# A change to a kernel

A Trainium2 kernel in Tile. Each change is traced through the code before it is run; then its result is given, and at the end why.

## The inputs

From the reference program:

~~~python
D_MODEL = 1024
BATCH = 1
SEQ = 512
DEPTH = 2
HEAD_DIM = 64
N_HEADS = 16
D_MIX = N_HEADS * HEAD_DIM
N_HEADS_A = 8
N_KV_A = 2
WINDOW = 128
N_HEADS_B = 4
MOBA_BLOCK = 256
MOBA_TOPK = 3
N_HEADS_C = 4
C_KV_LATENT = 128
N_IDX_HEADS = 4
IDX_DIM = 64
DSA_TOPK = 256
D_FF = 2816
N_BUCKETS = 32
MAX_DISTANCE = 128
RMS_EPS = 1e-6
Q_BLOCK = 128
A_Q = N_HEADS_A * HEAD_DIM
A_KV = N_KV_A * HEAD_DIM
B_QKV = N_HEADS_B * HEAD_DIM
C_Q = N_HEADS_C * HEAD_DIM
C_QIDX = N_IDX_HEADS * IDX_DIM
COL_SIZES = (A_Q, A_KV, A_KV, B_QKV, B_QKV, B_QKV, C_Q, C_KV_LATENT, C_QIDX, IDX_DIM, N_IDX_HEADS)
D_IN = A_Q + 2 * A_KV + 3 * B_QKV + C_Q + C_KV_LATENT + C_QIDX + IDX_DIM + N_IDX_HEADS
GRID_W = 64
CTX_LEN = 256
A_HEADS = 8
A_KV_HEADS = 2
A_WINDOW = 128
A_BLOCK = 128
B_HEADS = 8
NA_ROWS = 8
NA_COLS = 16
QA_W = A_HEADS * HEAD_DIM
KVA_W = A_KV_HEADS * HEAD_DIM
QKVB_W = B_HEADS * HEAD_DIM
EVEN_IN = QA_W + 2 * KVA_W + 3 * QKVB_W
EVEN_OUT = (A_HEADS + B_HEADS) * HEAD_DIM
def setup_inputs(seed=0):
    out = dict(first_inputs(seed))
    for name, value in second_inputs(seed + 1).items():
        if name != "x":
            out[name + "_2"] = value
    return out
def setup_inputs(seed=0):
    import zlib
    import numpy as np
    out = dict(_drawn_inputs(seed))
    spreads = {}
    factors = {'attn_sinks': 8.0,
     'kv_norm_c': 4.72,
     'norm_mix_2': 6.447,
     'a_q_norm_2': 8.0,
     'a_k_norm_2': 8.0,
     'a_sink_2': 8.0,
     'b_q_norm_2': 8.0,
     'b_k_norm_2': 8.0,
     'b_rpb_2': 8.0,
     'o_qa_norm_2': 8.0,
     'o_kva_norm_2': 6.425,
     'o_qn_nope_2': 8.0,
     'o_qn_rope_2': 8.0,
     'o_kn_nope_2': 8.0,
     'o_kn_rope_2': 8.0}
    for name, (base, spread) in spreads.items():
        noise = np.random.default_rng([zlib.crc32(name.encode()), seed]).standard_normal(out[name].shape)
        drawn = base * np.exp(spread * noise) if base else spread * noise
        out[name] = jnp.asarray(drawn.astype(out[name].dtype))
    for name, factor in factors.items():
        out[name] = (out[name] * factor).astype(out[name].dtype)
    return out
~~~

## The kernel

This version passes the check below. Parts that the changes do not touch are left out, as marked.

~~~python
import math
from contextlib import ExitStack, contextmanager
import numpy as np
import concourse.bass as bass
import concourse.tile as tile
from concourse import mybir
F32 = mybir.dt.float32
F32R = mybir.dt.float32r
I32 = mybir.dt.int32
AF = mybir.ActivationFunctionType
OP = mybir.AluOpType
PSUM = bass.MemoryType.PSUM
DRAM = bass.MemoryType.DRAM
D = 1024
T = 512
TC = 256
TT = T + TC
# ... lines 18 to 20 left out
LOW = -3e38
# ... lines 22 to 36 left out
CCOL = {}
# ... lines 38 to 40 left out
    CCOL[_n] = (NCST, _w)
# ... lines 42 to 67 left out
    for base, k0, nk in ((16, 8, 32), (0, 0, 24), (48, 40, 24)):
        c0 = np.clip(base + cq - 8, 0, 48)
        ck = k0 + np.arange(nk)
        ok = (ck[None, :] >= c0[:, None]) & (ck[None, :] < c0[:, None] + 16)
        ms.append(np.repeat(np.where(ok, 0.0, NEG).astype(np.float32), 8, axis=1))
# ... lines 73 to 93 left out
        self.x, self.c0, self.m, self.cond, self.name = x, c0, m, cond, name
        self.xs = self.acc = self.y = self.R = None
        self.fixed = False
    def chunk(self, d):
        return self.x[:, d, self.c0:self.c0 + self.m]
class Net:
    def __init__(self, tc, ins, out, stop=None, only2=False):
        self.tc, self.nc, self.ins, self.out, self.stop = tc, tc.nc, ins, out, stop
# ... lines 102 to 105 left out
    def mm(self, ps, lhsT, rhs, start, stop):
        self.nc.tensor.matmul(ps, lhsT, rhs, start=start, stop=stop)
# ... lines 108 to 118 left out
    def lo(self, out, x, hi):
        self.nc.vector.tensor_tensor(out, x, hi.bitcast(F32), op=OP.subtract)
    def weights(self, src, kc, m=128):
        nc = self.nc
        raw = self.wraw.tile([128, kc * m], F32, name="wraw")
        nc.sync.dma_start(raw if len(src.shape) == 2 else raw.rearrange("p (d c) -> p d c", d=src.shape[1]), src)
        hi = self.whi.tile([128, kc * m], F32R, name="whi")
        nc.scalar.copy(hi, raw)
        lo = self.wlo.tile([128, kc * m], F32R, name="wlo")
        self.lo(lo, raw, hi)
        return [(hi[:, k * m:(k + 1) * m], lo[:, k * m:(k + 1) * m]) for k in range(kc)]
    def psum(self, name="mm", n=512):
        return self.pp.tile([128, n], F32, name=name, bufs=self.banks[name])
    def tmp(self, n=512):
        return self.tp.tile([128, n], F32, name="t", bufs=self.tbufs)
    def pump(self, n=1):
        for _ in range(n):
# ... lines 136 to 144 left out
    def vec(self, name, i=0, n=1):
        c = VCOL[name] + i
        return self.vecs[:, c:c + n]
# ... lines 148 to 151 left out
        for _ in range(3):
# ... lines 153 to 157 left out
    def rstd_y(self, acc, nt, dim, tag="mm"):
        nc = self.nc
        ps = self.psum(tag)
# ... lines 161 to 167 left out
    def rstd_rows(self, y, nt, tag="mm"):
        R = self.rp.tile([128, nt * 128], F32, name="R%d" % nt)
        for j0 in range(0, nt, 4):
# ... lines 171 to 180 left out
    def consts(self, es):
        nc, tc = self.nc, self.tc
        cp = es.enter_context(tc.tile_pool(name="consts", bufs=1))
# ... lines 184 to 188 left out
        self.c_E = cp.tile([4, 128], F32R, name="E4")
        with tc.tile_pool(name="set", bufs=1, side="right", reuse_waits="tile") as sp:
# ... lines 191 to 195 left out
        self.c_ones = self.cst("ones", cp)
        self.mod = cp.tile([128, 2, 48, 2], F32, name="mod")
        self.ones = cp.tile([128, 1], F32, name="ones")
# ... lines 199 to 232 left out
        with self.tc.tile_pool(name="ps", bufs=1, space=PSUM, reuse_waits="tile") as self.pp:
            yield
    def pipeline(self, units):
        depth = max(len(u) for u in units)
        for t in range(len(units) + depth - 1):
            for k in range(depth):
# ... lines 239 to 255 stand in the diff
        for i, _ in enumerate(main):
            want = total * (i + 1) // n
            while done < want and next(fill, False) is not False:
                done += 1
            done = max(done, want)
    def push(self, d, g):
        nc = self.nc
        x = self.x[:, d, :]
        hi = self.xsp.tile([128, T], F32R, name="xs")
        nc.scalar.activation(hi, x, AF.Copy, scale=self.vecs[:, g + d:g + d + 1])
        lo = self.xsp.tile([128, T], F32R, name="xs")
# ... lines 267 to 269 left out
        sq = self.tmp()
# ... lines 271 to 278 left out
    def residual(self, d, ps, scale, g):
        self.nc.vector.scalar_tensor_tensor(self.x[:, d, :], ps, scale, self.x[:, d, :], op0=OP.mult, op1=OP.add)
        if g == "final":
# ... lines 282 to 285 left out
            else:
                sq = self.tmp()
# ... lines 288 to 294 left out
    def ffn(self, l, which, nxt, hook=None):
        nc = self.nc
        gu, dn = self.ins["gu%d" % which], self.ins["dn%d" % which]
        with ExitStack() as es:
            ap = es.enter_context(self.tc.tile_pool(name="act", bufs=20, reuse_waits="tile"))
            es.enter_context(self.psums(mm=8))
            cond = es.enter_context(self.tc.tile_pool(name="cond", bufs=1, reuse_waits="tile"))
# ... lines 302 to 361 left out
    def pv(self, o_ps, blocks, vs):
        for b, (pt, v) in enumerate(zip(blocks, vs)):
            self.mm(o_ps, pt, v, b == 0, b == len(blocks) - 1)
# ... lines 365 to 372 left out
        ps = self.psum("pt")
        for c in range(nh // 2):
            nc.tensor.transpose(ps[:, c * 128:(c + 1) * 128], o[:, c * 128:(c + 1) * 128], self.ident)
        src = ps[:, :nh * 64].rearrange("p (c q) -> p c q", q=128)
        hi, lo = dst
        nc.scalar.copy(hi[:, :, cols], src)
        nc.vector.tensor_tensor(lo[:, :, cols], src, hi[:, :, cols].bitcast(F32), op=OP.subtract)
    def mixer1(self, l, nxt):
        nc, tc = self.nc, self.tc
        win, wo = self.ins["win"], self.ins["wo"]
        with ExitStack() as es:
            ap = es.enter_context(tc.tile_pool(name="act", bufs=1, reuse_waits="tile"))
            self.op = es.enter_context(tc.tile_pool(name="mtmp", bufs=1, reuse_waits="tile"))
# ... lines 386 to 389 left out
            def proj(b, dst, scale=1.0):
# ... lines 391 to 399 left out
                if R is None:
                    wait.append((dst, p, scale))
# ... lines 402 to 414 left out
            def new(name, *shape, dt=F32, bufs=1):
                return ap.tile([128, *shape], dt, name=name, bufs=bufs)
# ... lines 417 to 512 left out
                    u["pt"] = ptb = self.op.tile([128, 512], F32, name="ptb", bufs=2)
# ... lines 514 to 652 left out
                w = self.wraw.tile([128, D], F32, name="wraw")
# ... lines 654 to 692 left out
        new = not s.fixed
# ... lines 694 to 706 left out
        for _ in range(delay):
            yield
        s.y = self.rstd_y(s.acc, s.m // 128, D)
        for _ in range(gap):
# ... lines 711 to 737 left out
        for _ in norm:
            pass
    def mlp2(self, l, sts, first, tail):
# ... lines 741 to 744 left out
        with ExitStack() as es:
            ap = es.enter_context(self.tc.tile_pool(name="act", bufs=20, reuse_waits="tile"))
# ... lines 747 to 782 left out
            def down(g):
                xss = [hidden(g, s) for s in sts]
                for d in range(8):
# ... lines 786 to 791 left out
                    if g == 3 and tail is None:
                        nc.sync.dma_start(self.out[d], sts[0].chunk(d))
            start()
            for g in range(4):
                for f in range(max(8 * g + (1 if g else 0), 2), 8 * g + 8):
                    up(f)
                if g < 3:
                    up(8 * g + 8)
                if g < 3 or tail is None:
# ... lines 801 to 809 stand in the diff
        v, y, w = self.small("hv", 16), self.small("hy", 16), self.small("hw", 16)
        v, y, w = v[:, :m], y[:, :m], w[:, :m]
        nc.vector.tensor_scalar(v, ps[:, :m], EPS, None, op0=OP.add)
        self.rsqrt(y, v, w)
        ys = self.sm.tile([128, nt, 4], F32R, name="ys%d" % nt)
        y3 = y.rearrange("p (j c) -> p j c", c=2)
        nc.vector.tensor_scalar(ys[:, :, 0:2], y3, qscale, None, op0=OP.mult)
# ... lines 817 to 828 stand in the diff
        return rows
    def cst(self, name, pool, rows=128):
        c, n = CCOL[name]
        t = pool.tile([rows, n], F32, name="c_" + name)
        self.nc.scalar.dma_start(t, self.ins["cst"][:rows, c:c + n])
        return t
    def bands(self, n):
        return [(512 * j, min(512 * j + 512, n)) for j in range((n + 511) // 512)]
    def even_mixer(self, lat, ctx, pre, xc_pool):
        nc, tc, ins = self.nc, self.tc, self.ins
# ... lines 839 to 845 stand in the diff
            def new(p, name, *shape, dt=F32, bufs=1, rows=128):
# ... lines 847 to 860 stand in the diff
                    if b in pre:
                        st["ps"] = pre[b]
                    else:
                        w = self.weights(ins["ewin"][b], 8)
                        st["ps"] = [self.psum(), self.psum()]
                        for k, _ in enumerate(self.lin(w, [lat.xs, ctx.xs], [st["ps"][0], st["ps"][1][:, :TC]])):
                            if k % 2:
# ... lines 868 to 878 stand in the diff
                            s = s.rearrange("p (r c) -> p c r", r=8)
                        nc.scalar.activation(d, s, AF.Copy, scale=gain)
                        nc.scalar.activation(sq[:, c0:c1], p[:, :c1 - c0], AF.Square)
                    st["sq"] = sq
                def stats(st):
                    st["y"] = self.head_stats(st["sq"], self.c_ones[:, 0:2], 6, qscale)
                def rows(st):
                    st["rows"] = self.head_rows(st["y"], 6)
                def final(st):
                    for c0, c1 in self.bands(TT):
                        p = self.psum()
                        r = st["rows"][:, c0:c1]
                        if colmajor and c0 == 0:
                            r = r.rearrange("p (r c) -> p c r", r=8)
# ... lines 893 to 910 stand in the diff
                            d = d.rearrange("p (c r) -> p c r", r=8)
                            s = s.rearrange("p (r c) -> p c r", r=8)
                        nc.vector.tensor_copy(d, s)
                    st["t"] = t
                return proj(b, [evac, lambda st: finish(st["t"], b)])
            def tr(out, in_):
                nc.tensor.transpose(out, in_, self.ident[:in_.shape[0], :in_.shape[0]])
            def va_t(t, b):
                for j0, k in ((0, 4), (4, 2)):
# ... lines 920 to 926 stand in the diff
                for j, s in enumerate((64, 192, 320, 512)):
                    tr(p[:, j * 128:(j + 1) * 128], t[:, s:s + 128])
                nc.scalar.copy(vb[:, 0:4, c], p.rearrange("p (a b) -> p a b", b=128))
                p = self.psum("pt")
                tr(p[:, 0:128], t[:, 640:768])
                tr(p[:64, 128:256], t[:, 0:64])
                tr(p[:64, 256:384], t[:, 448:512])
# ... lines 934 to 950 stand in the diff
                def __getitem__(job, k):
                    if k not in job.t:
                        job.t[k] = self.psum("o") if k == "o" else self.small(k)
                    return job.t[k]
            def attend(job, j, n, make, blocks, sk, fin):
                u = {}
                def s1():
                    u["s"] = s = new(wp, "s", 640, bufs=2)
                    src, mx = make(s)
                    nm = job["nm"][:, j:j + 1]
# ... lines 961 to 980 left out
                def s3():
# ... lines 982 to 984 left out
                    if fin is not None:
                        if sk is not None:
                            e = job["e"]
                            nc.vector.tensor_add(e, job["nm"], sinkp)
                            nc.scalar.activation(e, e, AF.Exp)
                            nc.vector.tensor_add(job["den"], job["den"], e)
                        nc.vector.reciprocal(job["den"], job["den"])
                        u["o"] = self.o_norm(job["o"], job["den"], 8)
                def s4():
                    p = self.psum("pt")
                    for c in range(4):
                        tr(p[:, c * 128:(c + 1) * 128], u["o"][:, c * 128:(c + 1) * 128])
                    fin(p)
                return [s1, s2, s3] + ([s4] if fin is not None else [])
            def out_a(c0):
                def f(p):
# ... lines 1001 to 1040 stand in the diff
                    job = Job()
                    for c, b in order_a:
                        j, rows = 2 * c + b, slice(64 * b, 64 * b + 64)
                        q = kq[rows, c, T + t * 128:T + (t + 1) * 128]
                        def make(s, q=q, rows=rows, c=c, job=job, j=j):
                            p = self.psum("s")
                            self.mm(p[:, :256], q, kk(rows, c), True, True)
                            mx = job["mx"][:, j:j + 1]
                            nc.vector.tensor_reduce(out=mx, in_=p[:, :256], op=OP.max, axis=mybir.AxisListType.X)
                            return p[:, :256], mx
                        us.append(attend(job, j, 256, make, [(k * 128, 128, vf(k, c, b)) for k in range(2)],
# ... lines 1052 to 1063 stand in the diff
            zero = new(pb, "zero", 256)
            nc.vector.memset(zero, 0.0)
            bias = [new(pb, "bias%d" % k, 8, n) for k, n in enumerate((256, 192, 192))]
            rpb = ins["rpb"]
# ... lines 1068 to 1085 left out
                def f(p):
                    for c in range(4):
                        s = p[:, c * 128:(c + 1) * 128]
                        hi, lo = ob[c][perm_j is None]
                        if perm_j is None:
                            dh, dl = hi[:, c0:c0 + 128], lo[:, c0:c0 + 128]
                        else:
                            s = s.rearrange("p (c r) -> p r c", r=8)
                            dh, dl = [t.rearrange("p (r c) -> p r c", c=64)[:, :, 16 * perm_j:16 * perm_j + 16]
                                      for t in (hi, lo)]
                        nc.scalar.copy(dh, s)
                        nc.vector.tensor_tensor(dl, s, dh.bitcast(F32), op=OP.subtract)
# ... lines 1098 to 1109 left out
                    def make(s, q=q, rows=rows, c=c, h=h, k0=k0, k1=k1, nl=nl, kind=kind, job=job):
                        p = self.psum("s")
                        self.mm(p[:, :nl], q, kb[rows, c, k0:k1], True, True)
                        self.mm(p[:, nl:nl + 256], q, kb[rows, c, T:TT], True, True)
                        mx, mx2 = job["mx"][:, h:h + 1], job["mx2"][:, h:h + 1]
                        nc.vector.tensor_tensor_reduce(s[:, :nl], p[:, :nl], bias[kind][:, h, :], 1.0, LOW,
                                                       op0=OP.add, op1=OP.max, accum_out=mx)
                        nc.vector.tensor_tensor_reduce(s[:, nl:nl + 256], p[:, nl:nl + 256], zero, 1.0, mx,
                                                       op0=OP.add, op1=OP.max, accum_out=mx2)
                        return s[:, :nl + 256], mx2
# ... lines 1120 to 1129 left out
            def fill_b():
                for c in range(4):
                    oah.append(split())
                    for s, (hi, lo) in zip((lat, ctx), oah[-1]):
                        src = oa[:, c, :T] if s is lat else oa[:, c, T:]
# ... lines 1135 to 1148 left out
            for h in range(8):
                if h in (3, 6):
                    next(fb)
                bias_of(h)
            self.weave(self.pipeline(units_b), sum(map(len, units_b)), fb, 12)
            for _ in fb:
                pass
            self.tail = lambda d, s: (wout(d, 4), [o[s is ctx] for o in ob])
# ... lines 1157 to 1163 stand in the diff
            def new(p, name, *shape, dt=F32, bufs=1, rows=128):
                return p.tile([rows, *shape], dt, name=name, bufs=bufs)
            cq = [[new(mp, "cq%d%d" % (c, s), T, dt=F32R) for s in range(2)] for c in range(3)]
            ckv = [[new(mp, "ckv%d%d" % (c, s), TT, dt=F32R) for s in range(2)] for c in range(2)]
            kt = [[[new(mp, "kt%d%d%d" % (a, b, s), TT, dt=F32R) for s in range(2)] for b in range(2)] for a in range(2)]
            s1 = es.enter_context(ExitStack())
            tp = self.rp = pool(s1, "odt")
            self.rowp = tp
# ... lines 1172 to 1174 left out
            def proj(b, sts):
                w = self.weights(ins["owin"][b], 8)
                ps = [self.psum()[:, :s.m] for s in sts]
                for _ in self.lin(w, [s.xs for s in sts], ps):
                    pass
                return ps
            def evac(b, g, ps):
                n = sum(p.shape[1] for p in ps)
                r = raw[b] = new(tp, "raw%d" % b, n)
                sq = new(tp, "sq", n, bufs=2) if g in acc else new(tp, "acc" + g, n)
# ... lines 1185 to 1216 left out
            of_pool = right.enter_context(tc.tile_pool(name="of", bufs=1, side="right", reuse_waits="tile"))
            of = of_pool.tile([128, 8, T], F32, name="of")
            gp = right.enter_context(tc.tile_pool(name="grp", bufs=1, side="right", reuse_waits="tile"))
# ... lines 1220 to 1237 left out
                    def mm(k):
                        if k == 0:
                            st["p"] = self.psum()
                        self.mm(st["p"], ckv[k][0][:, ts], w[k][0], k == 0, False)
                        self.mm(st["p"], ckv[k][0][:, ts], w[k][1], False, False)
                        self.mm(st["p"], ckv[k][1][:, ts], w[k][0], False, k == 1)
# ... lines 1244 to 1270 left out
                    def mm(k):
                        if k == 0:
                            st["p"] = self.psum()[:, :384]
                        self.mm(st["p"], cq[k][0][:, ts], w[k][0], k == 0, False)
                        self.mm(st["p"], cq[k][0][:, ts], w[k][1], False, False)
                        self.mm(st["p"], cq[k][1][:, ts], w[k][0], False, k == 2)
# ... lines 1277 to 1359 left out
            with ExitStack() as s2:
# ... lines 1361 to 1383 left out
                    def turn(g):
                        p = self.psum()
                        for b in range(2):
                            for e in range(2):
                                nc.tensor.transpose(p[:, b * 256 + e * 128:b * 256 + e * 128 + 128],
                                                    u[e][:, (2 * g + b) * 128:(2 * g + b + 1) * 128], self.ident)
                        hi, lo = [new(tp, n, 512, dt=F32R, bufs=3) for n in ("ph", "pl")]
                        nc.scalar.copy(hi, p)
                        self.lo(lo, p, hi)
                        u["p", g] = hi, lo
                    def pv(g):
                        o = o_ps[:, ip * 256:(ip + 1) * 256]
                        for b in range(2):
                            for x in range(2):
                                self.mm(o, vhl[h // 4][:, 2 * g + b, h % 4, :], u["p", g][x][:, b * 256:(b + 1) * 256],
                                        g + b + x == 0, g + b + x == 4)
                        if g == 2:
                            r, q = slice(64 * hh, 64 * hh + 64), slice(64 - 64 * hh, 128 - 64 * hh)
                            t = new(tp, "sh", 256, bufs=2)
                            nc.scalar.copy(t[r], o[q])
                            nc.vector.tensor_add(of[r, c, ip * 256:(ip + 1) * 256], o[r], t[r])
# ... lines 1405 to 1444 left out
                prev = late = None
                for n in range(34):
                    cur = attend(n // 2, n % 2, jobs[n // 4]) if n < 32 else None
                    if n % 8 == 0 and n < 32:
                        for _ in fill:
                            pass
                        fill = chain(*[f(x) for f, x, _ in ahead[n // 8]])
                    for kind, g in (("s", 0), ("t", 0), ("o", 2), ("s", 1), ("t", 1), ("o", 0), ("t", 2), ("o", 1)):
# ... lines 1453 to 1458 left out
                        elif kind == "o" and g == 2 and late:
                            late[2](2)
                            if n % 4 == 1:
                                fill = chain(finish(n // 4 - 1, jobs[n // 4 - 1]), fill)
                        next(fill, None)
                    prev, late = cur, prev
                for _ in fill:
                    pass
            xp = pool(es, "os")
            for c in range(5, 8):
                hi, lo = [new(xp, "os%d%d" % (c, i), T, dt=F32R) for i in range(2)]
                nc.scalar.copy(hi, of[:, c, :])
                self.lo(lo, of[:, c, :], hi)
                os_.append((hi, lo))
            right.close()
        return os_
    def dump(self):
        for c in range(8):
# ... lines 1477 to 1483 stand in the diff
            self.dp = pool("scratch", 1, space=DRAM)
            self.sm = pool("sm", 4)
            self.xp = pool("x", 1)
            self.accp = pool("acc", 1, side="right", reuse_waits="tile")
            self.wraw, self.whi, self.wlo = pool("wraw", 3), pool("whi", 2), pool("wlo", 2)
            self.x = self.xp.tile([128, 8, T], F32, name="x")
            self.lat, self.ctx = Stream(self.x, 0, T, 0, "lat"), Stream(None, 0, TC, 1, "ctx")
            self.xs_stack = es.enter_context(ExitStack())
# ... lines 1492 to 1501 left out
    def prepare_ctx(self, es):
        nc, ctx = self.nc, self.ctx
        pool = es.enter_context(self.tc.tile_pool(name="ctx0", bufs=1, reuse_waits="tile"))
        ctx.x = pool.tile([128, 8, TC], F32, name="xc0")
        nc.scalar.dma_start(ctx.x, self.ins["ctxT"].rearrange("c p m -> p c m"))
        def steps():
# ... lines 1508 to 1514 left out
            while True:
                keep = self.rp, self.xsp
# ... lines 1517 to 1523 left out
    def block1(self):
        nc, tc, ins = self.nc, self.tc, self.ins
        with ExitStack() as e1:
            pool = lambda name, bufs, **k: e1.enter_context(tc.tile_pool(name=name, bufs=bufs, **k))
            eb = e1.enter_context(ExitStack())
            bt = eb.enter_context(tc.tile_pool(name="bias", bufs=1, side="right"))
# ... lines 1530 to 1539 left out
            self.rp = pool("R", 2, reuse_waits="tile")
            self.xsp = pool("xs", 16, reuse_waits="tile")
            self.tbufs = 3
            self.tp = pool("tmp", 3, reuse_waits="tile")
# ... lines 1544 to 1563 left out
    def enter2(self):
        nc, lat, ctx, ins = self.nc, self.lat, self.ctx, self.ins
        ws = [self.weights(ins["ewin"][b], 8) for b in range(2)]
        pl = [self.psum() for _ in ws]
# ... lines 1568 to 1586 left out
        lat.R = self.rstd_rows(y12, 4, "pt")
# ... lines 1588 to 1592 left out
        if not self.only2:
            R = self.rstd_rows(y, 4, "pt")
            for d in range(8):
                nc.vector.scalar_tensor_tensor(self.x[:, d, :], self.x[:, d, :], self.vec("final_norm", d), R,
                                               op0=OP.mult, op1=OP.mult)
        return {b: [pl[b], pc[b]] for b in range(2)}
    def block2(self):
        nc, tc, ins = self.nc, self.tc, self.ins
        lat, ctx = self.lat, self.ctx
        with ExitStack() as e2:
# ... lines 1603 to 1609 stand in the diff
                self.xsp = self.xsp2
                with ExitStack() as c0, self.psums(mm=8):
# ... lines 1612 to 1619 stand in the diff
                        self.square_acc(lat, d)
            self.xsp = self.xsp2
            with self.psums(mm=3, s=2, pt=2, o=1):
                with tc.tile_pool(name="R0", bufs=2, reuse_waits="tile") as self.rp:
                    pre = self.enter2()
# ... lines 1625 to 1630 stand in the diff
            self.by_stream((lat, ctx), self.tail, 0, 16, self.normalise(lat, 0, 1, 4, 4), 2)
            if self.stop == "m2_0":
                return self.dump()
            self.mlp2(0, (lat, ctx), (lat, ctx), self.normalise(lat, 1, 0, 2, 2))
            if self.stop == "mlp_0":
                return self.dump()
            with ExitStack() as eo:
                ws = [self.weights(ins["owin"][b], 8) for b in (3, 4)]
# ... lines 1639 to 1651 left out
                xp = open_(eo, "xs1")
                lat.xs = [[xp.tile([128, T], F32R, name="xs%d%d" % (d, i)) for i in range(2)] for d in range(8)]
# ... lines 1654 to 1664 left out
def layout(inputs):
    f = {k: np.asarray(v) for k, v in inputs.items()}
    a = {}
    def blocks(w):
        *b, K, M = w.shape
        w = w.reshape(*b, K // 128, 128, M // 128, 128)
        n = len(b)
        w = w.transpose(*range(n), n + 2, n + 1, n, n + 3)
        return np.ascontiguousarray(w.reshape(*b, M // 128, 128, K))
# ... lines 1674 to 1684 left out
    qa, ka, va, qb, kb, vb, qc, ckv, qi, ki, wi = [w[:, :, o[i]:o[i + 1]] for i in range(11)]
    pair = np.concatenate([np.r_[h * 64:(h + 1) * 64] for c in range(4) for h in (c, c + 4)])
# ... lines 1687 to 1710 left out
    put("o_kr", np.concatenate([gr, gr[swap], gr, gr[swap]]).reshape(128, 1))
    a["vecs"] = v
    a["cst"] = constants()
    a["ctxT"] = np.ascontiguousarray(f["ctx_2"][0].T.reshape(8, 128, TC))
    a["cond"] = np.concatenate([f["c_2"], f["c_ctx_2"][None]])
    a["ada_w"] = np.ascontiguousarray(f["ada_w_2"].transpose(0, 2, 1).reshape(2, 48, 128, D))
    a["mlp_w1"], a["mlp_w2"] = blocks(f["mlp_w1_2"]), blocks(f["mlp_w2_2"])
# ... lines 1718 to 1726 stand in the diff
    kr = w[:, 640:]
    a["owin"] = blocks(np.concatenate([w[:, :640], kr, kr[:, swap], kr, kr[:, swap]], axis=1))
    w = f["o_w_uq_2"][0].reshape(3, 128, 4, 4, 96)
    w = np.concatenate([w[..., :64].reshape(3, 128, 4, 256), w[..., 64:].reshape(3, 128, 4, 128)], axis=3)
# ... lines 1731 to 1733 left out
    a["owo"] = blocks(f["o_w_out_2"][0])
    return a
def kernel(**inputs):
# ... lines 1737 to 1740 left out
    ins = {k: nc.dram_tensor("in_" + k, v.shape, mybir.dt.from_np(v.dtype), kind="ExternalInput").ap()
# ... lines 1742 to 1747 left out
~~~

## The check

Each version is built for the chip and then run in the instruction-level simulator with its race detector on. The run must end, and the outputs must be finite and agree with the reference within bounds. A version can fail by a data race, a semaphore race, a deadlock, NaN or inf, wrong values, a read of memory that it has not written, or a refusal by the build. The simulator fills memory that was never written with NaN and refuses most reads of bytes that still belong to an earlier tile. Tile gives a tile its slot at its first write; tiles of one tag take their slots in the order in which the code first writes them, while other ready work may be reordered; a deadlock over slots is found when the kernel is built.

## Change 1, to the kernel above

~~~diff
--- before.py
+++ after.py
@@ -239,17 +239,14 @@
                 if 0 <= t - k < len(units) and k < len(units[t - k]):
                     units[t - k][k]()
                     yield
-    def pipeline2(self, units):
+    def skewed(self, units, t0, t1):
         depth = max(len(u) for u in units)
-        for t in range(len(units) + depth - 1):
-            for k in range(depth):
+        for t in range(t0, t1):
+            for k in reversed(range(depth)):
                 if 0 <= t - k < len(units) and k < len(units[t - k]):
-                    u = units[t - k]
-                    g = u[k]()
+                    g = units[t - k][k]()
                     if g is not None:
                         yield from g
-                    if k == len(u) - 1:
-                        self.fin.add(id(u))
                     yield
     def weave(self, main, n, fill, total):
         done = 0
@@ -801,9 +798,9 @@
                     down(g)
             if tail is not None:
                 self.by_stream(sts, lambda d, s: (weights(d, 3), hidden(3, s)), l, 40, tail, 2)
-    def head_stats(self, sq, ones, nt, qscale):
+    def head_stats(self, sq, ones, nt, qscale, tag="mm"):
         nc = self.nc
-        ps = self.psum()
+        ps = self.psum(tag)
         for j in range(nt):
             self.mm(ps[:, 2 * j:2 * j + 2], sq[:, j * 128:(j + 1) * 128], ones, True, True)
         m = 2 * nt
@@ -817,12 +814,12 @@
         nc.vector.scalar_tensor_tensor(ys[:, :, 2:4], y3, qscale, ys[:, :, 0:2].bitcast(F32),
                                        op0=OP.mult, op1=OP.subtract)
         return ys
-    def head_rows(self, ys, nt):
+    def head_rows(self, ys, nt, tag="mm"):
         nc = self.nc
         rows = self.rowp.tile([4, nt * 128], F32R, name="rows")
         for j0 in range(0, nt, 4):
             k = min(4, nt - j0)
-            pr = self.psum()
+            pr = self.psum(tag)
             for j in range(k):
                 nc.tensor.transpose(pr[:4, j * 128:(j + 1) * 128], ys[:, j0 + j, :].bitcast(F32), self.ident)
             nc.scalar.copy(rows[:, j0 * 128:(j0 + k) * 128], pr[:4, :k * 128])
@@ -839,7 +836,9 @@
         with ExitStack() as es:
             pool = lambda stack, name, **k: stack.enter_context(tc.tile_pool(name=name, bufs=1, reuse_waits="tile", **k))
             mp = pool(es, "ev")
-            wp = self.op = pool(es, "evtmp")
+            kept = self.dp.tile([8, 128, T], F32, name="kept")
+            for d in range(8):
+                nc.sync.dma_start(kept[d], lat.chunk(d))
             pa_stack = es.enter_context(ExitStack())
             pa = pool(pa_stack, "eva")
             self.rowp = pa_stack.enter_context(tc.tile_pool(name="rows", bufs=1, reuse_waits="tile"))
@@ -847,14 +846,15 @@
                 return p.tile([rows, *shape], dt, name=name, bufs=bufs)
             kb, qb, vb = new(mp, "kb", 4, TT), new(mp, "qb", 4, TT), new(mp, "vb", 7, 512)
             oa = new(mp, "oa", 4, TT)
-            cos, sin, perm = self.cst("cos", pa), self.cst("sin", pa), self.cst("perm", pa)
+            perm = self.cst("perm", pa)
             mask_a = self.cst("mask_a", pa)
             sink = new(pa, "sink", 8)
             nc.scalar.dma_start(sink, bass.AP(tensor=ins["a_sink"].tensor, offset=0, ap=[[0, 128], [1, 8]]))
-            sinkp = new(pa, "sinkp", 8)
-            for b in range(2):
-                nc.vector.tensor_copy(sinkp[:, b::2], sink[:, 4 * b:4 * b + 4])
-            qa, ka, va = new(pa, "qa", 4, TT), new(pa, "ka", TT), new(pa, "va", 6, 128)
+            room = self.xp.tile([128, 8, T], F32R, name="x").rearrange("p d m -> p (d m)")
+            ka = [[room[:, (2 * b + i) * TT:(2 * b + i + 1) * TT] for i in range(2)] for b in range(2)]
+            cos, sin = self.cst("cos", pa), self.cst("sin", pa)
+            va = [room[:, 4 * TT:].rearrange("p (t b d) -> p t b d", b=2, d=128), new(pa, "vac", 2, 2, 128, dt=F32R)]
+            qa = {}
             def proj(b, fin):
                 st = {}
                 def mm():
@@ -868,11 +868,12 @@
                                 yield
                     fin[0](st)
                 return [mm] + [(lambda f=f: f(st)) for f in fin[1:]]
-            def qk(b, dst, gain, qscale, rope, colmajor):
+            def qk(b, dst, gain, qscale, keep, colmajor):
                 def evac(st):
-                    sq = new(pa, "w768", TT, bufs=4)
+                    st["d"] = new(pa, "qk", TT, bufs=2) if keep else dst
+                    sq = new(pa, "w768", TT, bufs=2)
                     for (c0, c1), p in zip(self.bands(TT), st["ps"]):
-                        d = dst[:, c0:c1]
+                        d = st["d"][:, c0:c1]
                         s = p[:, :c1 - c0]
                         if colmajor and c0 == 0:
                             d = d.rearrange("p (c r) -> p c r", r=8)
@@ -893,18 +894,18 @@
                             self.mm(p[:, :c1 - c0].rearrange("p (c r) -> p c r", r=8), self.c_E, r, True, True)
                         else:
                             self.mm(p[:, :c1 - c0], self.c_E, r, True, True)
-                        nc.vector.tensor_mul(dst[:, c0:c1], dst[:, c0:c1], p[:, :c1 - c0])
+                        nc.vector.tensor_mul(st["d"][:, c0:c1], st["d"][:, c0:c1], p[:, :c1 - c0])
                 def rotate(st):
-                    p = self.psum()
-                    self.mm(p, perm, dst[:, :T], True, True)
-                    t = new(pa, "w768", TT, bufs=4)
+                    p, d = self.psum(), st["d"]
+                    self.mm(p, perm, d[:, :T], True, True)
+                    t = new(pa, "w768", TT, bufs=2)
                     nc.vector.tensor_mul(t[:, :T], p, sin)
-                    nc.vector.tensor_mul(dst[:, :T], dst[:, :T], cos)
-                    nc.vector.tensor_add(dst[:, :T], dst[:, :T], t[:, :T])
-                return proj(b, [evac, stats, rows, final] + ([rotate] if rope else []))
+                    nc.vector.tensor_mul(d[:, :T], d[:, :T], cos)
+                    nc.vector.tensor_add(d[:, :T], d[:, :T], t[:, :T])
+                return proj(b, [evac, stats, rows, final] + ([rotate, lambda st: dst(st["d"])] if keep else []))
             def vproj(b, finish):
                 def evac(st):
-                    t = new(pa, "w768", TT, bufs=4)
+                    t = new(pa, "w768", TT, bufs=2)
                     for (c0, c1), p in zip(self.bands(TT), st["ps"]):
                         d, s = t[:, c0:c1], p[:, :c1 - c0]
                         if finish is not va_t and c0 == 0:
@@ -920,7 +921,25 @@
                     p = self.psum("pt")
                     for j in range(k):
                         tr(p[:, j * 128:(j + 1) * 128], t[:, (j0 + j) * 128:(j0 + j + 1) * 128])
-                    nc.scalar.copy(va[:, j0:j0 + k, :].rearrange("p a b -> p (a b)"), p[:, :k * 128])
+                    src = p[:, :k * 128].rearrange("p (j b d) -> p j b d", b=2, d=64)
+                    v = va[j0 // 4]
+                    hi, lo = v[:, :, :, :64], v[:, :, :, 64:]
+                    nc.scalar.copy(hi, src)
+                    nc.vector.tensor_tensor(lo, src, hi.bitcast(F32), op=OP.subtract)
+            def half(b):
+                return slice(64 * b, 64 * b + 64)
+            def keys(t):
+                for b in range(2):
+                    for r in (b, 1 - b):
+                        nc.scalar.copy(ka[b][0][half(r)], t[half(b)])
+                        nc.vector.tensor_tensor(ka[b][1][half(r)], t[half(b)], ka[b][0][half(b)].bitcast(F32), op=OP.subtract)
+            def queries(c):
+                def f(t):
+                    qa[c] = [new(pa, "qa%d" % e, TT, dt=F32R, bufs=2) for e in range(2)]
+                    for e in range(2):
+                        nc.scalar.copy(qa[c][e][half(e)], t[half(e)])
+                        nc.vector.tensor_tensor(qa[c][e][half(1 - e)], t[half(e)], qa[c][e][half(e)].bitcast(F32), op=OP.subtract)
+                return f
             def vb_t(t, b):
                 c = slice((b - 6) * 128, (b - 5) * 128)
                 p = self.psum("pt")
@@ -934,17 +953,145 @@
                 nc.scalar.copy(vb[:, 4, c], p[:, 0:128])
                 nc.vector.tensor_copy(vb[:64, 5:7, c], p[:64, 128:384].rearrange("p (a b) -> p a b", b=128))
             va_u = vproj(0, va_t)
-            ka_u = qk(1, ka, self.vec("a_k"), 1.0, True, False)
-            qa_u = [qk(2 + c, qa[:, c, :], self.vec("a_q"), 0.125, True, False) for c in range(4)]
+            ka_u = qk(1, keys, self.vec("a_k"), 1.0, True, False)
+            qa_u = [qk(2 + c, queries(c), self.vec("a_q"), 0.125, True, False) for c in range(4)]
             vb_u = [vproj(6 + c, vb_t) for c in range(4)]
             kb_u = [qk(10 + c, kb[:, c, :], self.vec("b_k"), 1.0, False, True) for c in range(4)]
             qb_u = [qk(14 + c, qb[:, c, :], self.vec("b_q"), 0.125, False, True) for c in range(4)]
-            all_u = [va_u, ka_u] + qa_u + vb_u + kb_u + qb_u
-            dense = self.pipeline2(all_u)
-            left = sum(len(u) + 4 for u in all_u)
-            while id(qa_u[3]) not in self.fin:
-                next(dense)
-                left -= 1
+            def attend_a(c, it, st):
+                b, u = c // 2, {}
+                if it < 4:
+                    lo = max(it - 1, 0)
+                    n1 = (it + 1 - lo) * 128
+                    nxt = 0 < it < 3
+                    tiles = list(range(lo, it + 1)) + [4, 5] + ([it + 1] if it < 3 else [])
+                else:
+                    tiles = [4, 5]
+                n = 128 * len(tiles)
+                def score(e):
+                    if not st:
+                        st.update({k: new(pa, k, 12, bufs=2) for k in ("mx", "nm", "den")})
+                    j = 2 * it + e
+                    mx, nm = st["mx"][:, j:j + 1], st["nm"][:, j:j + 1]
+                    q = qa[c][e][:, it * 128:(it + 1) * 128]
+                    def dot(o, k0, k1):
+                        for i, k in enumerate(ka[b]):
+                            self.mm(o, q, k[:, k0:k1], i == 0, i == 1)
+                    s = u[e] = new(pa, "s", 640, bufs=4)
+                    p = self.psum("s")
+                    if it < 4:
+                        dot(p[:, :n1], lo * 128, (it + 1) * 128)
+                        dot(p[:, n1:n1 + 256], T, TT)
+                        if it == 0:
+                            dot(p[:, 384:512], 128, 256)
+                        m0, m = (128, 512) if it == 0 else (0, n1 + 256)
+                        nc.vector.tensor_tensor_reduce(s[:, :m], p[:, :m], mask_a[:, m0:m0 + m], 1.0, LOW,
+                                                       op0=OP.add, op1=OP.max, accum_out=nm if nxt else mx)
+                        if nxt:
+                            p = self.psum("s")
+                            dot(p[:, :128], (it + 1) * 128, (it + 2) * 128)
+                            nc.vector.tensor_tensor_reduce(s[:, 512:640], p[:, :128], mask_a[:, 512:640], 1.0, nm,
+                                                           op0=OP.add, op1=OP.max, accum_out=mx)
+                        src = s[:, :n]
+                    else:
+                        dot(p[:, :256], T, TT)
+                        src = p[:, :256]
+                        nc.vector.tensor_reduce(out=mx, in_=src, op=OP.max, axis=mybir.AxisListType.X)
+                    nc.vector.tensor_scalar(nm, mx, sink[:, 2 * c + e:2 * c + e + 1], -1.0, op0=OP.max, op1=OP.mult)
+                    nc.scalar.activation(s[:, :n], src, AF.Exp, bias=nm, accum_out=st["den"][:, j:j + 1])
+                parts = [tiles[k:k + 2] for k in range(0, len(tiles), 2)]
+                def turn(g):
+                    w = 256 * len(parts[g])
+                    p = self.psum("pt")
+                    for k in range(len(parts[g])):
+                        for e in range(2):
+                            x = 256 * g + 128 * k
+                            tr(p[:, k * 256 + e * 128:k * 256 + e * 128 + 128], u[e][:, x:x + 128])
+                    hi, lo = [new(pa, x, 512, dt=F32R, bufs=2)[:, :w] for x in ("ph", "pl")]
+                    nc.scalar.copy(hi, p[:, :w])
+                    self.lo(lo, p[:, :w], hi)
+                    u["p", g] = hi, lo
+                def pv(g):
+                    if g == 0 and it % 2 == 0:
+                        st["o"] = self.psum("o")
+                    o = st["o"].rearrange("p (e i q) -> p e i q", e=2, i=2)
+                    for k, t in enumerate(parts[g]):
+                        for i in range(2):
+                            self.mm(o[:, :, it % 2, :], va[t // 4][:, t % 4, b, :],
+                                    u["p", g][i][:, k * 256:(k + 1) * 256].rearrange("p (e q) -> p e q", e=2),
+                                    g + k + i == 0, (g, k, i) == (len(parts) - 1, len(parts[g]) - 1, 1))
+                    if g == len(parts) - 1 and it % 2:
+                        for e in range(2):
+                            t = new(pa, "sh", 256, bufs=2)
+                            x = st["o"][:, 256 * e:256 * e + 256]
+                            nc.scalar.copy(t[half(e)], x[half(1 - e)])
+                            nc.vector.tensor_add(oa[half(e), c, (it - 1) * 128:(it + 1) * 128], x[half(e)], t[half(e)])
+                return score, turn, pv, len(parts)
+            def finish_a(c, st):
+                den, e = st["den"], st["mx"]
+                pair = sink[:, None, 2 * c:2 * c + 2].to_broadcast([128, 6, 2])
+                nc.vector.tensor_tensor(e.rearrange("p (i e) -> p i e", e=2), st["nm"].rearrange("p (i e) -> p i e", e=2),
+                                        pair, op=OP.add)
+                nc.scalar.activation(e, e, AF.Exp)
+                nc.vector.tensor_add(den, den, e)
+                nc.vector.reciprocal(den, den)
+                ys = new(pa, "ys", 6, 4, dt=F32R, bufs=2)
+                d3 = den.rearrange("p (i h) -> p i h", h=2)
+                nc.vector.tensor_copy(ys[:, :, 0:2], d3)
+                nc.vector.tensor_tensor(ys[:, :, 2:4], d3, ys[:, :, 0:2].bitcast(F32), op=OP.subtract)
+                yield
+                rows = self.head_rows(ys, 6, "pt")
+                yield
+                for c0, c1 in self.bands(TT):
+                    p = self.psum("pt")[:, :c1 - c0]
+                    self.mm(p, self.c_E, rows[:, c0:c1], True, True)
+                    nc.vector.tensor_mul(oa[:, c, c0:c1], oa[:, c, c0:c1], p)
+                yield
+            def attention_a(c, after):
+                st = {}
+                prev = late = None
+                for it in range(8):
+                    cur = attend_a(c, it, st) if it < 6 else None
+                    if cur:
+                        cur[0](0)
+                        yield
+                    if prev:
+                        prev[1](0)
+                        yield
+                    if late:
+                        late[2](late[3] - 1)
+                        yield
+                    if cur:
+                        cur[0](1)
+                        yield
+                    if prev:
+                        for g in range(1, prev[3]):
+                            prev[1](g)
+                            yield
+                            prev[2](g - 1)
+                            yield
+                    next(after, None)
+                    prev, late = cur, prev
+                self.after = finish_a(c, st)
+            us = [va_u, ka_u, qa_u[0], *vb_u, qa_u[1], *kb_u[:2], qa_u[2], *kb_u[2:], qa_u[3], *qb_u]
+            cuts = (0, 10, 14, 18, 22, 24)
+            for _ in self.skewed(us, 0, cuts[1]):
+                pass
+            self.after = iter(())
+            for c in range(4):
+                t = cuts[c + 1:c + 3]
+                fill = self.skewed(us, *t)
+                n = sum(1 + 4 * (k == 0) for x in range(*t) for k in range(8) if 0 <= x - k < len(us) and k < len(us[x - k]))
+                self.weave(attention_a(c, self.after), 50, fill, n)
+                for _ in fill:
+                    pass
+            for _ in self.after:
+                pass
+            pa_stack.close()
+            wp = self.op = pool(es, "evtmp")
+            self.x = lat.x = self.xp.tile([128, 8, T], F32, name="x")
+            for d in range(8):
+                nc.sync.dma_start(self.x[:, d, :], kept[d])
             class Job:
                 def __init__(job):
                     job.t = {}
@@ -1001,40 +1148,6 @@
                     nc.scalar.copy(oa[:, :, c0:c0 + 128], p.rearrange("p (c q) -> p c q", q=128))
                 return f
             order_a = [(c, b) for c in range(4) for b in range(2)]
-            units_a = []
-            for i in range(4):
-                job = Job()
-                for c, b in order_a:
-                    j, h, rows = 2 * c + b, c + 4 * b, slice(64 * b, 64 * b + 64)
-                    q = qa[rows, c, i * 128:(i + 1) * 128]
-                    kk = ka[rows, :]
-                    lo, hi = max(i - 1, 0), i + 1
-                    n1 = (hi - lo) * 128 + 256 + (128 if i == 0 else 0)
-                    nxt = 0 < i < 3
-                    def make(s, q=q, kk=kk, i=i, lo=lo, n1=n1, nxt=nxt, job=job, j=j):
-                        p = self.psum("s")
-                        nl = (i + 1 - lo) * 128
-                        self.mm(p[:, :nl], q, kk[:, lo * 128:(i + 1) * 128], True, True)
-                        self.mm(p[:, nl:nl + 256], q, kk[:, T:TT], True, True)
-                        if i == 0:
-                            self.mm(p[:, 384:512], q, kk[:, 128:256], True, True)
-                        m0 = 128 if i == 0 else 0
-                        mx = job["mx"][:, j:j + 1]
-                        nc.vector.tensor_tensor_reduce(s[:, :n1], p[:, :n1], mask_a[:, m0:m0 + n1], 1.0, LOW,
-                                                       op0=OP.add, op1=OP.max, accum_out=mx)
-                        if nxt:
-                            p2 = self.psum("s")
-                            self.mm(p2[:, :128], q, kk[:, (i + 1) * 128:(i + 2) * 128], True, True)
-                            mx2 = job["mx2"][:, j:j + 1]
-                            nc.vector.tensor_tensor_reduce(s[:, 512:640], p2[:, :128], mask_a[:, 512:640], 1.0, mx,
-                                                           op0=OP.add, op1=OP.max, accum_out=mx2)
-                            mx = mx2
-                        return s[:, :n1 + (128 if nxt else 0)], mx
-                    vcol = slice(64 * b, 64 * b + 64)
-                    tiles = list(range(lo, i + 1)) + [4, 5] + ([i + 1] if i < 3 else [])
-                    blocks = [(k * 128, 128, va[:, t, vcol]) for k, t in enumerate(tiles)]
-                    units_a.append(attend(job, j, 128 * len(tiles), make, blocks, sink[:, h:h + 1],
-                                          out_a(i * 128) if (c, b) == order_a[-1] else None))
             def ctx_units(kq, kk, vf, sk, out, rev):
                 us = []
                 for t in range(2):
@@ -1052,12 +1165,6 @@
                                          sk and sink[:, c + 4 * b:c + 4 * b + 1],
                                          out(T + t * 128) if (c, b) == order_a[-1] else None))
                 return us
-            units_a += ctx_units(qa, lambda rows, c: ka[rows, T:TT], lambda k, c, b: va[:, 4 + k, 64 * b:64 * b + 64],
-                                 True, out_a, False)
-            self.weave(self.pipeline(units_a), sum(map(len, units_a)), dense, left)
-            for _ in dense:
-                pass
-            pa_stack.close()
             ctx.x = xc_pool().tile([128, 8, TC], F32, name="xc")
             pb = pool(es, "evb")
             J, mask_b = self.cst("J", pb), self.cst("mask_b", pb)
@@ -1157,7 +1264,6 @@
     def odd_mixer(self, es, lat, ctx, pre, xs_pool, ps_pool):
         nc, tc, ins = self.nc, self.tc, self.ins
         scale = 96.0 ** -0.5
-        self.fin = set()
         if True:
             pool = lambda stack, name, **k: stack.enter_context(tc.tile_pool(name=name, bufs=1, reuse_waits="tile", **k))
             mp = pool(es, "od")
@@ -1477,7 +1583,6 @@
             self.nc.sync.dma_start(self.out[c], self.x[:, c, :])
     def build(self):
         nc, tc, ins = self.nc, self.tc, self.ins
-        self.fin = set()
         with ExitStack() as es:
             pool = lambda name, bufs, **k: es.enter_context(tc.tile_pool(name=name, bufs=bufs, **k))
             self.consts(es)
@@ -1603,7 +1708,6 @@
             open_ = lambda stack, name, **k: stack.enter_context(
                 tc.tile_pool(name=name, bufs=1, reuse_waits="tile", **k))
             self.tbufs = 1
-            self.tp = open_(e2, "tmp")
             right = e2.enter_context(ExitStack())
             if self.only2:
                 self.open_xs()
@@ -1612,8 +1716,7 @@
                     self.load_cond(open_(c0, "cond"))
                     for _ in self.adaln():
                         pass
-                    self.rp = None
-                    self.rp = self.tp
+                    self.rp = self.tp = open_(c0, "tmp")
                     self.prepare_ctx(c0)
                     self.drain()
                     for d in range(8):
@@ -1625,6 +1728,7 @@
                     if self.stop == "b1":
                         return self.dump()
                 self.even_mixer(lat, ctx, pre, lambda: open_(right, "xc", side="right"))
+            self.tp = open_(e2, "tmp")
             ps_pool = e2.enter_context(ExitStack())
             ps_pool.enter_context(self.psums(mm=8))
             self.rp = open_(right, "nrm", side="right")
@@ -1718,9 +1822,8 @@
     w = f["e_w_in_2"][0]
     o = np.cumsum([0, 512, 128, 128, 512, 512, 512])
     qa, ka, va, qb, kb, vb = [w[:, o[i]:o[i + 1]] for i in range(6)]
-    a["ewin"] = blocks(np.concatenate([va, ka, qa[:, pair], vb, kb, qb], axis=1))
-    w = f["e_w_out_2"][0]
-    a["ewo"] = blocks(np.concatenate([w[pair], w[512:]]))
+    a["ewin"] = blocks(np.concatenate([va, ka, qa, vb, kb, qb], axis=1))
+    a["ewo"] = blocks(f["e_w_out_2"][0])
     a["a_sink"] = f["a_sink_2"]
     a["rpb"] = np.pad(f["b_rpb_2"][0], ((0, 0), (0, 0), (8, 8)))
     w = f["o_w_in_2"][0]
~~~

### Trace

1. Hunks in order.
 - `pipeline2` becomes `skewed(units, t0, t1)`, with stages in reverse order and `fin` dropped.
 - `head_stats` and `head_rows` take a PSUM tag.
 - `kept` (DRAM) saves `lat.x`. `room` is a second tile of tag "x" (one slot), holding `ka` and most of `va`.
 - `qk` writes a "qk" tile (2 slots) when `keep`. "w768" goes from 4 slots to 2.
 - New `keys`, `queries`, `attend_a`, `finish_a`, `attention_a`, with tags "qa0/1", "s", "ph", "pl", "sh", "mx", "nm", "den", "ys".
 - `evtmp` opens after `pa_stack.close()`, and x is reloaded from `kept`.
 - The old `units_a`, `sinkp` and `self.fin` go. The "tmp" pool moves. The weight layout loses `pair`.

2. The x slot. `nc.sync.dma_start(kept[d], lat.chunk(d))` reads old x. The first write into `room` (from `va_t` or `keys`) needs the single slot, so it waits for those eight reads. The width is 8·512 = 4096: `ka` takes 4·768 = 3072 columns and the rest is 1024 = 4·2·128 for `va[0]`. At the end `self.x = lat.x = self.xp.tile(...)` waits for all readers of `room`, and its loads depend on `kept`. Could something read old x in between? The printed projections read `lat.xs` and `ctx.xs`; the tail reads `lat.chunk` after `lat.x` has been rebound. That closes it.

3. Skew schedule. `us` has 18 units: va 0, ka 1, qa0 2, vb 3–6, qa1 7, kb 8–9, qa2 10, kb 11–12, qa3 13, qb 14–17. A kept qk has 6 stages, so `dst` runs at index+5: ka t=6, qa0 t=7, qa1 t=12, qa2 t=15, qa3 t=18. The cuts give a prologue of t 0–9, then 10–13, 14–17, 18–21 and 22–23. Attention 0 needs qa0 (7), attention 1 qa1 (12), attention 2 qa2 (15), attention 3 qa3 (18). Each is written in an earlier segment. The last qb stage is t=20, before 24.

4. Slots of the dense part. "qa": qa2 at t=15 reuses qa0, whose readers ended with attention 0; qa3 at 18 reuses qa1, after attention 1. "qk": qa1 first writes at t=7, when ka ended at 6; qa2 at 10 follows qa0 at 7; qa3 at 13 follows qa1 at 12. "w768" with two slots: at one t, rotate (k=4) uses one and finishes with it, stats (k=1) ends the previous `sq`, and k=0 then takes a new one. At most two are live, so two suffice.

5. Operand values. In `keys`, r=b runs first, so `ka[b][0][half(b)]` exists before both subtractions read it. Both SBUF inputs start on `half(b)`, so no differing start quadrants arise, a case the Trainium skill's VectorE page warns about. `qa[c][e]` holds hi on one half and lo on the other, while `ka[b]` repeats its key head on both halves. Two 128-row products therefore give (hi+lo)·khi + (hi+lo)·klo. Heads 2c, 2c+1 use kv head c//2, matching unpaired `qa` columns, `sink[2c+e]` and the unpermuted `ewo`.

6. Scores. it=0: n1=128, then context at 128:384 and tile 1 at 384:512, with mask from 128 to 640. it=1: n1=256, context to 512, next tile into `s[512:640]`; tiles [0,1,4,5,2], n=640. it=3: n=512. it=4,5: context only, 256. For `nxt`, the first maximum goes to `nm` and seeds the second, which ends in `mx`; `nm` is then rewritten as minus max(mx, sink). Every column j=0..11 of mx, nm and den is written before `finish_a` reads them.

7. Attention slots. it=1 has three parts: turn0, turn1, pv0, turn2, pv1, then at the next trip turn0 of it=2 and pv2. With two "ph"/"pl" slots, turn2 reuses turn0's after pv0, and the next turn0 reuses turn1's after pv1. "s" needs two current and two previous: four, as given.

8. PSUM "o", one bank. Does a start flag wipe an open sum? The Trainium skill's PSUM page says a first matmul clears written bits over the whole bank for the quadrants it writes, not the data. it=0's last pv runs at trip 2 before it=1's pv0, and it=1's last at trip 3 before it=2's pv0 takes a new tile. it=4 and it=5 run at trips 6 and 7. No two groups are open together. Output rows 0–63 carry v hi and 64–127 v lo; "sh" writes and reads only `half(e)`, one PSUM input per add.

9. "rows" has one slot, shared by the fill and `finish_a`. In attention 1, about seven main yields pass before `head_rows(ys, 6, "pt")`, when about five fill items have run: rotate qa2, final kb2, rows kb3, stats qa3, part of qb0's mm. So kb3's rows are live and their reader (t=15, k=3) comes later in code. `finish_a`'s copies wait, holding both "pt" banks. Is this a cycle? The awaited `final` uses tag "mm", `c_E` and kb; stage 0's two "mm" banks empty through its own evacuation. None of that needs "pt" or the new rows, so it is ready work that may go ahead. The next fill rows then wait on `finish_a`'s multiplies, whose "pt" predecessors need only qa1, ka and va, written earlier. No cycle is found.

10. Lifetimes of the statistics. "mx", "nm" and "den" have two slots. `finish_a(c)` is exhausted by its fourth of eight `next(after, None)` calls in attention c+1, before attention c+2 allocates. `finish_a(3)` is drained by the last loop.

11. Names. `sinkp` survives only under `sk is not None` in `attend`. The B call's argument is left out; a value other than None would already have applied the A sink to B. `wp` is set before the B units. Any `self.tmp()` use inside `enter2` and `bias_of` is left out.

12. Space in KiB. `ev` 50: kb 12, qb 12, vb 14, oa 12. `eva` and rows: qk 6, w768 6, vac 2, qa 12, s 10, ph/pl 8, sh 2, constants 7, rows 3, about 56. xs 48 if it holds hi and lo of both streams, x 16, weights 28. The sum is near 198 of about 208. Constants, small and acc tiles are only partly printed, so the total stays open. Moving "tmp" and `evtmp` out of this phase relieves it.

13. Weighing. No certain fault appears. The riskiest new access is the single "rows" slot shared by two interleaved users; it closes because `self.mm(p[:, :c1 - c0], self.c_E, r, True, True)` in `final` needs nothing held by `finish_a`. Tight space and any unprinted "tmp" users remain the residual risk. The forecast is a pass.

Verdict before the run: it passes the check (chance of passing: 75 in 100).

### Result

The version passed the check.

## Why change 1 passed

A near version deadlocked:

~~~text
DeadlockException: Deadlock detected!
Tile x_18186 (needed by I-18187, InstDMACopy from kernel.py::1095) is waiting for a slot of tag 'x' (without tag= or offset=, a tile's tag is its name) of pool 'x' (bufs=1); all of that tag's slots are held by x_15264.
Tile rows_15542 (needed by I-15548, InstTensorCopy from kernel.py::825) is waiting for a slot of tag 'rows' (without tag= or offset=, a tile's tag is its name) of pool 'rows' (bufs=1); all of that tag's slots are held by rows_15460.
[cut]
~~~

From that version to this one (the hunks that bear on the fault; 4 others are left out):

~~~diff
--- before.py
+++ after.py
@@ -243,5 +243,5 @@
         depth = max(len(u) for u in units)
         for t in range(t0, t1):
-            for k in range(depth):
+            for k in reversed(range(depth)):
                 if 0 <= t - k < len(units) and k < len(units[t - k]):
                     g = units[t - k][k]()
@@ -885,10 +883,10 @@
                     st["sq"] = sq
                 def stats(st):
-                    st["y"] = self.head_stats(st["sq"], self.c_ones[:, 0:2], 6, qscale, "pt")
+                    st["y"] = self.head_stats(st["sq"], self.c_ones[:, 0:2], 6, qscale)
                 def rows(st):
-                    st["rows"] = self.head_rows(st["y"], 6, "pt")
+                    st["rows"] = self.head_rows(st["y"], 6)
                 def final(st):
                     for c0, c1 in self.bands(TT):
-                        p = self.psum("pt")
+                        p = self.psum()
                         r = st["rows"][:, c0:c1]
                         if colmajor and c0 == 0:
~~~

The place most likely to break is the one-slot "rows" tile. The near version ran `for k in range(depth):`, so at t=4 qa0's `rows` (k=2) preceded ka's `final` (k=3), the reader of the older rows. Its `head_rows(st["y"], 6, "pt")` also put both `pr` tiles in the two "pt" banks. The new copy waits for the rows slot, that slot waits for `final`, and `final` needs a "pt" bank behind those `pr` tiles. That is a cycle.

The message shows the rows link of it: `rows_15542`, needed by I-15548, waits for `rows_15460`. The wait of `final` for a "pt" bank is in no printed line and follows from the code. The units are not named, so ka/qa0 is likely. `x_18186` behind `x_15264` is the later reload of x, stuck as a consequence.

The passing version has `reversed(range(depth))`, so `final` precedes the next unit's rows, and `self.psum()` in `rows` and `final`, so when `finish_a` holds "pt" and waits for rows, a fill `final` still has "mm". Either line alone was not run. The earlier passing `pipeline2` also ran forwards; "mm" has three banks there, which likely left one for `final`.

The rule, that slots of one tag go in code order while other ready work may move, comes from the stated check; the message shows only the waits. The near version got no program.

On a chip. No chip run of this version is shown, and a pass in the simulator leaves that open.

The trace in hindsight. Step 9 decided it: it found the single "rows" slot and closed the `finish_a` case with `final` on "mm". It did not test the units' own case, where the reversed order matters; step 1 only notes "stages in reverse order".

Step 9 is false in "about five fill items" and "part of qb0's mm": the fill total for t 14–17 is 9+9+8+9 = 35, and 35·7//50 = 4, ending with stats qa3. kb3's rows are still live, so its conclusion stands.

Step 11 rests on a left-out argument, and step 12 on partly unprinted tiles. The pass settles the space total and the "tmp" doubt for the build.

To carry over. When skewed stages share a one-slot tile, check that its last reader comes before the next writer in code order or, failing that, that the reader's PSUM tag is not fully held by tiles whose evacuation waits for that slot.
